# A change to a kernel

A Trainium2 kernel in Tile. Each change is traced through the code before it is run; then its result is given, and at the end why.

## The inputs

From the reference program:

~~~python
D_MODEL = 1024
BATCH = 1
SEQ = 256
DEPTH = 2
N_MIXERS = 2
N_SSM_LAYERS = (DEPTH + 1) // 2
N_ATT_LAYERS = DEPTH // 2
SSM_WIDTH = D_MODEL // 2
SSM_CH = 16
SSM_GROUPS = SSM_WIDTH // SSM_CH
SSM_STATE = 64
DT_MIN, DT_MAX = 1e-3, 1e-1
HEAD_DIM = 64
N_HEADS = D_MODEL // HEAD_DIM
N_KV_HEADS = N_HEADS // 4
KV_GROUP = N_HEADS // N_KV_HEADS
IDX_HEADS = max(4, D_MODEL // 128)
IDX_DIM = 64
TOPK_MAX = 256
Q_BLOCK = 128
ROPE_THETA = 10000.0
ATT_SPLITS = (N_HEADS * HEAD_DIM, N_KV_HEADS * HEAD_DIM, N_KV_HEADS * HEAD_DIM,
              IDX_HEADS * IDX_DIM, IDX_DIM, IDX_HEADS)
ATT_IN_COLS = sum(ATT_SPLITS)
D_FF = 4 * D_MODEL
NORM_EPS = 1e-6
DEPTH_2 = 1
SSD_EXPAND = 2
D_INNER = SSD_EXPAND * D_MODEL
SSD_HEAD_DIM = 64
SSD_HEADS = D_INNER // SSD_HEAD_DIM
SSD_GROUPS = 8
D_STATE = 128
SSD_CONV = 4
SSD_CHUNK = 128
SSD_CONV_DIM = D_INNER + 2 * SSD_GROUPS * D_STATE
SSD_NORM_GROUP = D_INNER // SSD_GROUPS
ATTN_WINDOWS = (128, 512, 2048)
ATTN_BLOCK = 128
def setup_inputs(seed=0):
    out = dict(first_inputs(seed))
    for name, value in second_inputs(seed + 1).items():
        if name != "x":
            out[name + "_2"] = value
    return out
def setup_inputs(seed=0):
    import zlib
    import numpy as np
    out = dict(_drawn_inputs(seed))
    spreads = {}
    factors = {'ssm_lam_re': 49.958,
     'norm1_g_2': 2.832,
     'ssd_conv_b_2': 8.0,
     'd_skip_2': 21.654,
     'ssd_norm_g_2': 4.318,
     'q_norm_g_2': 8.0,
     'k_norm_g_2': 8.0,
     'norm2_g_2': 3.214,
     'ffn_conv_b_2': 8.0}
    for name, (base, spread) in spreads.items():
        noise = np.random.default_rng([zlib.crc32(name.encode()), seed]).standard_normal(out[name].shape)
        drawn = base * np.exp(spread * noise) if base else spread * noise
        out[name] = __import__('jax').numpy.asarray(drawn.astype(out[name].dtype))
    for name, factor in factors.items():
        out[name] = (out[name] * factor).astype(out[name].dtype)
    return out
~~~

## The kernel

This version passes the check below. Parts that the changes do not touch are left out, as marked.

~~~python
import heapq
import math
from contextlib import ExitStack
import numpy as np
import concourse.bass as bass
import concourse.tile as tile
from concourse import mybir
from concourse._compat import with_exitstack
F32 = mybir.dt.float32
F32R = mybir.dt.float32r
I32 = mybir.dt.int32
BF16 = mybir.dt.bfloat16
AF = mybir.ActivationFunctionType
OP = mybir.AluOpType
AX = mybir.AxisListType
PSUM = bass.MemoryType.PSUM
T = 256
DM = 1024
KD = DM // 128
FF = 4096
WU = 1024
MAGIC = 12582912.0
NEG = -1e30
TAKEN = -3e38
EPS = 1e-6
# ... lines 26 to 28 left out
def kernel_body(ctx: ExitStack, tc: tile.TileContext, d: dict, out: bass.AP, stages=None):
# ... lines 30 to 32 left out
    const = ctx.enter_context(tc.tile_pool(name="const", bufs=1))
    act_p = ctx.enter_context(tc.tile_pool(name="acts", bufs=1))
    nrm_p = ctx.enter_context(tc.tile_pool(name="nrm", bufs=2))
    sm_p = ctx.enter_context(tc.tile_pool(name="sm", bufs=4))
    raw_p = ctx.enter_context(tc.tile_pool(name="raw", bufs=4))
    w_p = ctx.enter_context(tc.tile_pool(name="w", bufs=8))
    ps_mm = ctx.enter_context(tc.tile_pool(name="ps_mm", bufs=4, space=PSUM))
    ps_acc = ctx.enter_context(tc.tile_pool(name="ps_acc", bufs=2, space=PSUM))
    ident = const.tile([128, 128], F32, name="ident")
    load(ident, d["c_ident"])
    x = act_p.tile([128, 2, DM], F32, name="x")
    def load_x():
        for h in range(2):
            load(x[:, h, :], d["x"][0, h * 128:(h + 1) * 128, :])
    mhalf = const.tile([128, 8], F32, name="mhalf")
    dve.memset(mhalf, -0.5)
    xTh = act_p.tile([128, 2, KD, 128], F32R, name="xTh")
    xTl = act_p.tile([128, 2, KD, 128], F32R, name="xTl")
    HS = (slice(0, 128), slice(128, 256))
    def mm_tile():
        return ps_mm.tile([128, 512], F32, tag="mm", name="mm")
    def acc_tile():
        return ps_acc.tile([128, 1024], F32, tag="acc", name="acc")
# ... lines 56 to 58 left out
        def __init__(self, due, fn):
            self.due, self.fn, self.done = due, fn, False
        def run(self):
            if not self.done:
                self.done = True
                self.fn()
    def after(delay, fn):
        it = Later(clock[0] + delay, fn)
        clock[1] += 1
        heapq.heappush(pend, (it.due, clock[1], it))
        return it
    def tick(us):
        clock[0] += us
        while pend and pend[0][0] <= clock[0]:
            heapq.heappop(pend)[2].run()
    def need(*items):
        for it in items:
            while it is not None and not it.done:
                due, _, nx = heapq.heappop(pend)
                clock[0] = max(clock[0], due)
                nx.run()
    def split(hi, lo, src):
        act.copy(hi, src)
        dve.tensor_tensor(lo, src, hi.bitcast(F32), OP.subtract)
# ... lines 83 to 85 left out
    def room():
        wide = extra_w["pool"] is not None and stream["units"][stream["sent"]][3] in WIDE
        for p in (extra_w, base_w) if wide else (base_w,):
            if p["n"] < p["cap"]:
                return p
        return None
    def send():
        unit = stream["units"][stream["sent"]]
        src, home = unit[0], room()
# ... lines 95 to 101 left out
        raw = raw_p.tile([128, WU], F32, tag="raw", name="raw")
        hi = wp.tile([128, WU], F32R, tag="wh", name="wh")
        lo = wp.tile([128, WU], F32R, tag="wl", name="wl")
# ... lines 105 to 107 left out
    def pump():
        while stream["sent"] < len(stream["units"]) and room() is not None:
            send()
    def planned(w, r0, nr, c0, ncol):
        per = WU // ncol
        for k in range(0, nr, per):
            m = min(per, nr - k)
            yield k, m, w[(r0 + k) * 128:(r0 + k + m) * 128, c0:c0 + ncol].rearrange("(k p) n -> p k n", p=128)
    def plan(w, r0, nr, c0, ncol):
        stage = stream["stage"]
        stream["plan"].append((id(w), r0, nr, c0, ncol))
        for k, m, src in planned(w, r0, nr, c0, ncol):
            stream["units"].append([src, None, None, stage, None])
# ... lines 121 to 124 left out
        per = WU // ncol
# ... lines 126 to 135 left out
    def consumed(last):
        if last:
            stream["units"][stream["done"]][4]["n"] -= 1
            stream["done"] += 1
            pump()
    def half(t, k, h):
        return t[k][:, HS[h]] if isinstance(t, list) else t[:, h, k, :]
    def tok_mms(dst, aTh, aTl, h, units, k0=0, first=True, last=True, final=None):
        n = units[0][1].shape[1]
        cuts = [(a, min(n, a + 512)) for a in range(0, n, 512)]
        for i, (k, wh, wl, end) in enumerate(units):
            for m, (lhs, rhs) in enumerate(((aTh, wh), (aTh, wl), (aTl, wh))):
                for a, b in cuts:
                    pe.matmul(dst[:, a:b], half(lhs, k0 + k, h), rhs[:, a:b],
                              start=first and i == 0 and m == 0, stop=last and i == len(units) - 1 and m == 2)
            if (h == 1) if final is None else final:
                consumed(end)
            tick(n * 0.00127)
    def feat_mms(dst, aTh, aTl, units, c0, final=False):
        for i, (k, wh, wl, end) in enumerate(units):
            for m, (lhs, rhs) in enumerate(((wh, aTh), (wh, aTl), (wl, aTh))):
                pe.matmul(dst.rearrange("p (h t) -> p h t", h=2), lhs[:, c0:c0 + 128], rhs[:, :, k, :],
                          start=i == 0 and m == 0, stop=i == len(units) - 1 and m == 2)
            if final:
                consumed(end)
            tick(0.327)
    def gain_rows(src):
        g = nrm_p.tile([128, DM], F32, tag="gain", name="gain", bufs=2)
        load(g, src.partition_broadcast(128))
        return g
    HALVES = (slice(0, 512), slice(512, 1024))
    def row_rstd(src):
        ss = sm_p.tile([128, 3], F32, tag="ss", name="ss")
        junk = nrm_p.tile([128, 512], BF16, tag="junk", name="junk", bufs=1)
        for i, cs in enumerate(HALVES):
            act.activation(junk, src[:, cs], AF.Square, accum_out=ss[:, i:i + 1])
        dve.tensor_scalar(ss[:, 2:3], ss[:, 0:1], 1.0 / DM, EPS, OP.mult, OP.add)
        dve.scalar_tensor_tensor(ss[:, 2:3], ss[:, 1:2], 1.0 / DM, ss[:, 2:3], OP.mult, OP.add)
        r = sm_p.tile([128, 1], F32, tag="rstd", name="rstd")
        pool.tensor_tensor(r, ss[:, 2:3], mhalf[:, 0:1], OP.pow)
        return r
    def transposes(src, n=4):
        tp = mm_tile()
        for j in range(n):
            pe.transpose(tp[:, j * 128:(j + 1) * 128], src[:, j * 128:(j + 1) * 128], ident)
        clock[0] += 0.11 * n
        return tp
    def to_T(hi, lo, src, h, nk, plain=None):
        for a in range(0, nk, 4):
            tv = transposes(src[:, a * 128:(a + 4) * 128]).rearrange("p (k t) -> p k t", t=128)
            if plain is not None:
                act.copy(plain[a // 4][:, :, HS[h]], tv)
            else:
                split(hi[:, h, a:a + 4, :], lo[:, h, a:a + 4, :], tv)
    def pre_norm(h, gain, delay, plain=None):
        r = row_rstd(x[:, h, :])
        xs = nrm_p.tile([128, DM], F32, tag="xs", name="xs")
        for cs in HALVES:
            dve.scalar_tensor_tensor(xs[:, cs], x[:, h, cs], r, gain[:, cs], OP.mult, OP.mult)
        xready[h] = after(delay, lambda: to_T(xTh, xTl, xs, h, KD, plain))
    xready = [None, None]
    def post_norm(h, acc, gain):
        r = row_rstd(acc)
        t = nrm_p.tile([128, DM], F32, tag="xs", name="pn_t")
        for cs in HALVES:
            dve.scalar_tensor_tensor(t[:, cs], acc[:, cs], r, gain[:, cs], OP.mult, OP.mult)
            dve.tensor_tensor(x[:, h, cs], x[:, h, cs], t[:, cs], OP.add)
    def add_x(h, acc, scale=None):
        for cs in HALVES:
            if scale is None:
                dve.tensor_tensor(x[:, h, cs], x[:, h, cs], acc[:, cs], OP.add)
            else:
                dve.scalar_tensor_tensor(x[:, h, cs], acc[:, cs], scale, x[:, h, cs], OP.mult, OP.add)
    def relu2(mp, ps):
        r = mp.tile([128, 512], F32, tag="relu", name="relu")
        act.activation(r, ps, AF.Relu)
        dve.tensor_tensor(r, r, ps, OP.mult)
        return r
    EARLY = 2
    NC = FF // 512
    def mlp_plan(i):
        w1, w2 = W["mlp_w1"][i], W["mlp_w2"][i]
        for c in range(EARLY):
            plan(w1, 0, KD, c * 512, 512)
        for c in range(EARLY, NC):
            plan(w1, 0, KD, c * 512, 512)
            plan(w2, (c - EARLY) * 4, 4, 0, DM)
        plan(w2, (NC - EARLY) * 4, 4 * EARLY, 0, DM)
    def mlp(i, fin, hook):
        w1, w2 = W["mlp_w1"][i], W["mlp_w2"][i]
        acc = [acc_tile() for _ in range(2)]
        with tc.tile_pool(name=f"mlp{i}", bufs=2) as mp:
            def hid_tiles():
                return [mp.tile([128, 2, 4, 128], F32R, tag=t, name=t, bufs=3) for t in ("hh", "hl")]
# ... lines 230 to 262 left out
    def s5(hook):
        w_in, w_glu, w_out = d["ssm_w_in"][0], d["ssm_w_glu"][0], d["ssm_w_out"][0]
        NS = 16
        base_w["cap"] = 3
        st = ExitStack()
        pp = st.enter_context(tc.tile_pool(name="s5", bufs=1))
        rp = st.enter_context(tc.tile_pool(name="s5r", bufs=3))
        cosT = [pp.tile([128, 2, T], F32, name=f"cos{i}") for i in range(8)]
        sinT = [pp.tile([128, 2, T], F32, name=f"sin{i}") for i in range(8)]
        BT = pp.tile([128, 2, 4, 128], F32, name="BT")
        CT = pp.tile([128, 2, NS, 32], F32, name="CT")
        u = pp.tile([128, 4, T], F32, name="u")
        par = pp.tile([128, 52], F32, name="par")
        def wslot(tag):
            return w_p.tile([128, WU], F32, tag=tag, name="slot_" + tag)
        prow = sinT[7].rearrange("p e t -> p (e t)")[:16, :384].rearrange("p (j q) -> p j q", j=3)
        ldt = pp.tile([16, 2], F32, name="ldt")
        drow = pp.tile([4, 128], F32, name="drow")
        iota = pp.tile([128, T], F32, name="iota")
# ... lines 282 to 295 left out
        win = []
        for k in range(0, KD, 2):
            t = raw_p.tile([128, WU], F32, tag="raw", name="win")
# ... lines 299 to 301 left out
        halfpi = pp.tile([128, 1], F32, name="halfpi")
# ... lines 303 to 306 left out
        dve.tensor_copy(prow[:, 2, :].rearrange("s (e p) -> s e p", e=2), ldt[:, :, None].to_broadcast([16, 2, 64]))
        tp = mm_tile()
        for j in range(3):
            pe.transpose(tp[:, j * 16:(j + 1) * 16], prow[:, j, :], ident[:16, :16])
        pe.transpose(tp[:, 48:52], drow, ident[:4, :4])
        dve.tensor_copy(par, tp[:, :52])
        lr, li, ld, dsk = par[:, 0:16], par[:, 16:32], par[:, 32:48], par[:, 48:52]
        xTf = [wslot("wh").rearrange("p (k t) -> p k t", t=T), wslot("wl").rearrange("p (k t) -> p k t", t=T)]
        for h in range(2):
            pre_norm(h, g0, 0.0, xTf)
        need(*xready)
        def project(f):
            ps = mm_tile()
            for e in range(2):
                for k in range(KD):
                    pe.matmul(ps[:, e * T:(e + 1) * T], win[k][:, (f + e) * 128:(f + e + 1) * 128],
                              xTf[k // 4][:, k % 4, :], start=k == 0, stop=k == KD - 1)
            act.copy(u[:, f:f + 2], ps.rearrange("p (b t) -> p b t", t=T))
        def turn_C():
            for c in range(2):
                tp = mm_tile()
                for f4 in range(4):
                    pe.transpose(tp[:, f4 * 128:(f4 + 1) * 128], cnat[:, c, f4].rearrange("p e q -> p (e q)"), ident)
                tv = tp.rearrange("p (s e c) -> p s e c", e=2, c=16)
                for e in range(2):
                    es = slice(e * 64, (e + 1) * 64)
                    act.activation(CT[es, c, :, e * 16:(e + 1) * 16], tv[es, :, e, :], AF.Identity, scale=(1.0, -1.0)[c])
        project(0)
        sc = {}
        def s16(nm, dt=F32):
            if nm not in sc:
                sc[nm] = pp.tile([128, NS], dt, name="s_" + nm)
            return sc[nm]
        def exp_small(dst, src, nm):
            k, r, q, ki = s16("ek" + nm), s16("er" + nm), s16("eq" + nm), s16("ei" + nm, I32)
            dve.tensor_scalar(r, src, -86.0, 88.0, OP.max, OP.min)
            dve.tensor_scalar(k, r, 1.0 / math.log(2.0), MAGIC, OP.mult, OP.add)
            dve.tensor_scalar(k, k, -MAGIC, None, OP.add)
            l1 = 0.693359375
            dve.scalar_tensor_tensor(r, k, -l1, r, OP.mult, OP.add)
            dve.scalar_tensor_tensor(r, k, -(math.log(2.0) - l1), r, OP.mult, OP.add)
            dve.tensor_scalar(ki, k, 127.0, 8388608.0, OP.add, OP.mult)
            dve.tensor_scalar(q, r, 1.0 / 5040.0, None, OP.mult)
            for c in (720.0, 120.0, 24.0, 6.0, 2.0, 1.0):
                dve.scalar_tensor_tensor(q, q, 1.0 / c, r, OP.add, OP.mult)
            dve.scalar_tensor_tensor(dst, q, 1.0, ki.bitcast(F32), OP.add, OP.mult)
        mag, dt, th, lrd = s16("mag"), s16("dt"), s16("th"), s16("lrd")
# ... lines 354 to 361 left out
        for c in (c1, c2, c3):
            dve.scalar_tensor_tensor(th, q, -c, th, OP.mult, OP.add)
        f, fh, fln = s16("f"), s16("fh"), s16("fln")
        dve.tensor_scalar(f, th, 1.0 / (2 * math.pi), None, OP.mult)
        M2 = 1.5 * 2.0 ** 11
        dve.tensor_scalar(fh, f, M2, None, OP.add)
        dve.tensor_scalar(fh, fh, -M2, None, OP.add)
        dve.tensor_tensor(fln, fh, f, OP.subtract)
        S2 = 2 * math.pi * (1 - 2.0 ** -22)
        cs1, sn1, fc = s16("cs1"), s16("sn1"), s16("fc")
        dve.tensor_scalar(fc, f, 0.5, -0.5, OP.min, OP.max)
        act.activation(sn1, fc, AF.Sin, scale=S2)
        act.activation(fc, fc, AF.Abs)
        act.activation(cs1, fc, AF.Sin, scale=-S2, bias=halfpi)
        dve.tensor_tensor(lrd, lr, dt, OP.mult)
        exp_small(mag, lrd, "b")
        nr, ni, den, fr, fi, tmp = (s16(n) for n in ("nr", "ni", "den", "fr", "fi", "tmp"))
        dve.tensor_tensor(nr, mag, cs1, OP.mult)
        dve.tensor_scalar(nr, nr, -1.0, None, OP.add)
        dve.tensor_tensor(ni, mag, sn1, OP.mult)
        dve.tensor_tensor(den, lr, lr, OP.mult)
        dve.tensor_tensor(tmp, li, li, OP.mult)
# ... lines 384 to 395 left out
        for c in range(2):
            dve.tensor_tensor(b1, bnat[:, c], frb, OP.mult)
            dve.tensor_tensor(b2, bnat[:, 1 - c], fib, OP.mult)
            for e in range(2):
                es = slice(e * 64, (e + 1) * 64)
                dve.tensor_tensor(bpad[es, c, :, e, :], b1[es], b2[es], OP.subtract if c == 0 else OP.add)
        for c in range(2):
            tp = mm_tile()
            for f4 in range(4):
                pe.transpose(tp[:, f4 * 128:(f4 + 1) * 128],
                             bpad[:, c, f4 * 4:(f4 + 1) * 4].rearrange("p s e c -> p (s e c)"), ident)
            act.copy(BT[:, c], tp.rearrange("p (f q) -> p f q", q=128))
        def cols(i):
            a, s4 = divmod(i, 4)
            return [(2 * a + e) * 4 + s4 for e in range(2)]
        bus = {}
        def drive(i):
            a, s4 = divmod(i, 4)
            bu = bus[i] = acc_tile().rearrange("p (c f t) -> p c f t", c=2, f=2)
            qs = slice(s4 * 32, s4 * 32 + 32)
            for c in range(2):
                for e in range(2):
                    pe.matmul(bu[:, c, e, :], BT[qs, c, 2 * a + e, :], u[qs, 2 * a + e, :],
                              start=True, stop=True, tile_position=(s4 * 32, 0))
        drive(0)
        project(2)
        drive(1)
        turn_C()
        big = pp.tile([128, 1], F32, name="big")
        dve.memset(big, MAGIC)
        def table(i):
            A, K = cosT[i], sinT[i]
            L = rp.tile([128, 2, T], F32, tag="tab", name="tab", bufs=2)
            for e, sn in enumerate(cols(i)):
                act.activation(A[:, e], iota, AF.Identity, scale=fh[:, sn:sn + 1])
                act.activation(K[:, e], iota, AF.Identity, scale=f[:, sn:sn + 1], bias=big)
                act.activation(L[:, e], iota, AF.Identity, scale=fln[:, sn:sn + 1])
            dve.scalar_tensor_tensor(K, K, -MAGIC, A, OP.add, OP.subtract)
            dve.tensor_tensor(K, K, L, OP.add)
            dve.tensor_scalar(K, K, 0.5, -0.5, OP.min, OP.max)
            act.activation(A, K, AF.Abs)
            act.activation(sinT[i], K, AF.Sin, scale=-S2)
            act.activation(cosT[i], A, AF.Sin, scale=-S2, bias=halfpi)
        AHEAD = 3
        for i in range(AHEAD):
            table(i)
        def slots(w, n, ncol):
            o = []
            m = WU // ncol
            for k in range(0, n, m):
                t = wslot(("wh", "wl")[(k // m) % 2])
                load(t.rearrange("p (k n) -> p k n", n=ncol),
                     w[k * 128:(k + m) * 128, :].rearrange("(k p) n -> p k n", p=128))
                o += [t[:, j * ncol:(j + 1) * ncol] for j in range(m)]
            return o
        wg = slots(w_glu, 4, 512)
        wo = slots(w_out, 4, DM)
        hook()
        yps, prods = {}, {}
        def turn_in(i):
            bu, cs, sn = bus.pop(i), cosT[i], sinT[i]
            t1, t2, z1, z2, p3, p4 = prods[i] = [
                rp.tile([128, 2, T], F32, tag=f"r{n}", name=f"r{n}", bufs=2 if n in (2, 3) else 3) for n in range(6)]
            dve.tensor_tensor(t1, bu[:, 0], cs, OP.mult)
            dve.tensor_tensor(t2, bu[:, 1], sn, OP.mult)
            pool.tensor_tensor(t1, t1, t2, OP.add)
            dve.tensor_tensor(p3, bu[:, 1], cs, OP.mult)
            dve.tensor_tensor(p4, bu[:, 0], sn, OP.mult)
            pool.tensor_tensor(p3, p3, p4, OP.subtract)
        def turn_out(i):
            cs, sn = cosT[i], sinT[i]
            t1, t2, z1, z2, p3, p4 = prods[i]
            for z, t in ((z1, t1), (z2, p3)):
                for e, cn in enumerate(cols(i)):
                    dve.tensor_tensor_scan(z[:, e], mag[:, cn:cn + 1].to_broadcast([128, T]), t[:, e], 0.0,
                                           OP.mult, OP.add)
            dve.tensor_tensor(t1, z1, cs, OP.mult)
            dve.scalar_tensor_tensor(t2, z2, -1.0, sn, OP.mult, OP.mult)
            dve.tensor_tensor(p3, z1, sn, OP.mult)
            dve.tensor_tensor(p4, z2, cs, OP.mult)
            prods[i] = ((0, t1), (0, t2), (1, p3), (1, p4))
        def emit_y(i):
            a, s4 = divmod(i, 4)
            if s4 == 0:
                yps[a] = [mm_tile() for _ in range(2)]
            qs = slice(s4 * 32, s4 * 32 + 32)
            for e, cn in enumerate(cols(i)):
                for n, (c, pr) in enumerate(prods[i]):
                    pe.matmul(yps[a][e][qs, :T], CT[:, c, cn, :], pr[:, e, :], start=n == 0, stop=n == 3,
                              tile_position=(0, s4 * 32))
            if s4 == 3:
                for e in range(2):
                    f4 = 2 * a + e
                    dve.scalar_tensor_tensor(u[:, f4], u[:, f4], dsk[:, f4:f4 + 1], yps[a][e][:, :T], OP.mult, OP.add)
        def gelu(a):
            for e in range(2):
                act.activation(u[:, 2 * a + e], u[:, 2 * a + e], AF.Gelu_apprx_tanh)
        gps = []
        def glu(f4, k0):
            for k in (k0, k0 + 1):
                pe.matmul(gps[f4][:, :T], wg[k][:, f4 * 128:(f4 + 1) * 128], u[:, k, :], start=k == 0, stop=k == 3)
        turn_in(0)
        for i in range(8):
            if i + 2 < 8:
                drive(i + 2)
            if i + 1 < 8:
                turn_in(i + 1)
            if i + AHEAD < 8:
                table(i + AHEAD)
            turn_out(i)
            emit_y(i)
            if i in (5, 7):
                gelu(i == 7)
            if i == 6:
                for g in (acc_tile(), acc_tile()):
                    gps += [g[:, cs] for cs in HALVES]
            if i >= 6:
                for f4 in (2 * i - 12, 2 * i - 11):
                    glu(f4, 0)
        base_w["cap"] = 5
        pump()
        uh = [cosT[k // 2][:, k % 2] for k in range(4)]
        v = [sinT[k // 2][:, k % 2] for k in range(4)]
        for a in range(2):
            act.activation(cosT[a], u[:, 2 * a:2 * a + 2], AF.Copy, scale=0.5)
        for f4 in range(4):
            glu(f4, 2)
            act.activation(v[f4], gps[f4][:, :T], AF.Tanh, scale=0.5)
            dve.scalar_tensor_tensor(v[f4], v[f4], 1.0, uh[f4], OP.add, OP.mult)
        for h in range(2):
            acc = acc_tile()
            for k in range(4):
                for cs in HALVES:
                    pe.matmul(acc[:, cs], v[k][:, HS[h]], wo[k][:, cs], start=k == 0, stop=k == 3)
            tick(6.9)
            fin(h, acc)
        base_w["cap"] = 8
        st.close()
    def rope(dst, tmp, src, cos, sin, nh):
        cb = cos[:, None, :].to_broadcast([128, nh, 64])
        dve.tensor_tensor(dst, src, cb, OP.mult)
        for a, b in ((0, 32), (32, 0)):
            sb = sin[:, None, a:a + 32].to_broadcast([128, nh, 32])
            dve.tensor_tensor(tmp[:, :, a:a + 32], src[:, :, b:b + 32], sb, OP.mult)
        dve.tensor_tensor(dst, dst, tmp, OP.add)
    def heads(t):
        return t.rearrange("p (n e) -> p n e", e=64)
    def dsa_plan():
        w_in, w_out = W["att_w_in"][0], W["att_w_out"][0]
        for n in range(2):
            plan(w_in, 0, KD, 1536 + 292 * n, 292)
        for c0 in (1024, 0, 512):
            plan(w_in, 0, KD, c0, 512)
        plan(w_out, 0, KD, 0, DM)
    def dsa(hook):
        w_in, w_out = W["att_w_in"][0], W["att_w_out"][0]
        st = ExitStack()
        sp = st.enter_context(tc.tile_pool(name="dsa", bufs=1))
        rp = st.enter_context(tc.tile_pool(name="dsat", bufs=2))
        cosr = sp.tile([128, 2, 64], F32, name="cosr")
        sinr = sp.tile([128, 2, 64], F32, name="sinr")
        base = sp.tile([128, T], F32, name="base")
# ... lines 558 to 560 left out
        pj = sp.tile([128, 2, 584], F32, name="pj")
        wis = sp.tile([128, 2, 8], F32, name="wis")
        qiT = sp.tile([128, 2, 4, 128], F32, name="qiT")
        kiT = sp.tile([128, T], F32, name="kiT")
        bias = sp.tile([128, 2, T], F32, name="bias")
        kv = sp.tile([128, 2, 512], F32, name="kv")
        kT = sp.tile([128, 4, T], F32, name="kT")
        qT = sp.tile([128, 2, 8, 128], F32, name="qT")
        NK = (128, 256)
        ti, tk, tq, tix = {}, {}, {}, {}
        def idx_T(h, io):
# ... lines 572 to 576 left out
            sco = rp.tile([128, T], F32, tag="sco", name="sco")[:, :nk]
            def scores(j0):
# ... lines 579 to 587 left out
                for e in range(2):
                    rel = rp.tile([128, per, nk], F32, tag="PT", name="rel")
# ... lines 590 to 599 left out
            def topk(j0):
                scores(j0)
                bs = base[:, T - nk:]
                dve.scalar_tensor_tensor(sco, bs, 1e30, sco, OP.add, OP.add)
                m8 = rp.tile([128, 8], F32, tag="m8", name="m8")
                for _ in range(8):
                    dve.max(m8, sco)
                    dve.match_replace(sco, m8, sco, TAKEN)
                dve.tensor_scalar(sco, sco, TAKEN, 1e30, OP.is_equal, OP.mult)
                dve.tensor_tensor(bias[:, h, :nk], sco, bs, OP.add)
# ... lines 610 to 612 left out
                def first():
                    scores(0)
                    tix[h] = after(2.0, lambda: topk(2))
                tix[h] = after(1.5, first)
        units = [block(w_in, 0, KD, 1536 + 292 * n, 292) for n in range(2)]
        for h in range(2):
# ... lines 619 to 624 left out
            io = rp.tile([128, 10, 64], F32, tag="S", name="io")
            it = rp.tile([128, 9, 64], F32, tag="rt", name="it", bufs=1)
# ... lines 627 to 629 left out
        def tok_chunk(c0, fn):
            units = block(w_in, 0, KD, c0, 512)
            for h in range(2):
                ps = mm_tile()
                tok_mms(ps, xTh, xTl, h, units)
                fn(h, ps)
        def on_kv(h, ps):
            act.copy(kv[:, h], ps)
            kr = rp.tile([128, 4, 2, 64], F32, tag="S", name="kr")
            kt = rp.tile([128, 4, 64], F32, tag="rt", name="kt", bufs=1)
            rope(kr[:, :, 0, :], kt, heads(kv[:, h, :256]), cosr[:, h], sinr[:, h], 4)
            act.copy(kr[:, :, 1, :], kr[:, :, 0, :])
            tk[h] = after(3.0, lambda: act.copy(
                kT[:, :, HS[h]], transposes(kr.rearrange("p n a e -> p (n a e)")).rearrange("p (j t) -> p j t", t=128)))
        def on_q(n):
            def fn(h, ps):
                qr = rp.tile([128, 8, 64], F32, tag="S", name="qr")
                qt = rp.tile([128, 8, 64], F32, tag="rt", name="qt", bufs=1)
                rope(qr, qt, heads(ps), cosr[:, h], sinr[:, h], 8)
                tq[h, n] = after(3.6, lambda: act.copy(
                    qT[:, h, n * 4:n * 4 + 4],
                    transposes(qr.rearrange("p n e -> p (n e)")).rearrange("p (j t) -> p j t", t=128)))
            return fn
        oh, ol = xTh, xTl
        fins = {}
        def att(h, n):
# ... lines 656 to 661 left out
            S = rp.tile([128, 4, T], F32, tag="S", name="S")[:, :, :nk]
            mx = rp.tile([128, 4], F32, tag="mx", name="mx")
            den = rp.tile([128, 4], F32, tag="den", name="den")
# ... lines 665 to 681 left out
            def turn_P():
                PTs = []
                for s in range(nk // 128):
# ... lines 685 to 688 left out
                    PT = rp.tile([128, 2, 2, 128], F32, tag="PT", name="PT")
                    act.copy(PT, tp.rearrange("p (j e t) -> p j e t", j=2, e=2))
                    PTs.append(PT)
                def pv():
                    ops = mm_tile()
                    for s, PT in enumerate(PTs):
                        for e in range(2):
                            pe.matmul(ops[e * 64:e * 64 + 64, :256].rearrange("p (j t) -> p j t", j=2),
                                      kv[:, s, 256 + n * 64:256 + n * 64 + 64], PT[:, :, e, :],
                                      start=s == 0, stop=s == nk // 128 - 1, tile_position=(0, e * 64))
                    clock[0] += 0.5 * len(PTs)
                    split(oh[:, h, 2 * n:2 * n + 2, :], ol[:, h, 2 * n:2 * n + 2, :],
                          ops[:, :256].rearrange("p (j t) -> p j t", j=2))
                fins[h, n] = after(1.1, pv)
            fins[h, n] = after(3.2 + nk * 0.011, turn_P)
        def settle(h):
            for n in range(4):
                need(starts[h, n])
                while not fins[h, n].done:
                    need(fins[h, n])
# ... lines 709 to 722 left out
    ZC, XC, DTC, QC, KC, VC, GSC, GAC = 0, 2048, 6144, 6176, 7712, 9248, 10784, 11808
# ... lines 724 to 739 left out
        for k0 in range(0, 16, 4):
            plan(wsp, k0, 4, 0, DM)
        plan(wo, 0, KD, 0, DM)
    def mix2(hook):
        w_in, wsp, wap, wo = (W[n][0] for n in ("w_in_2", "w_ssd_proj_2", "w_attn_proj_2", "w_out_2"))
        st = ExitStack()
        lp = st.enter_context(tc.tile_pool(name="m2l", bufs=1))
        dtcs = lp.tile([128, 2, 64], F32, name="dtcs")
        csT = lp.tile([32, 2, T], F32R, name="csT")
        dec = lp.tile([128, 32], F32, name="dec")
        cwb = lp.tile([128, 5, 32], F32, name="cwb")
        sng = lp.tile([128, 16], F32, name="sng")
        dsk = lp.tile([128, 16], F32, name="dsk")
        epsc = lp.tile([128, 1], F32, name="epsc")
        dve.memset(epsc, EPS)
        ga = lp.tile([128, 2, DM], F32, name="ga")
        xp = st.enter_context(tc.tile_pool(name="m2x", bufs=34))
        xbc = [xp.tile([128, T], F32, tag="f1k", name="xbc") for _ in range(32)]
        yst = ExitStack()
        yp = yst.enter_context(tc.tile_pool(name="m2y", bufs=1))
        yah = yp.tile([128, 2, 4, 128], F32R, name="yah")
        yal = yp.tile([128, 2, 4, 128], F32R, name="yal")
        def tok_chunk(c0, fn):
            units = block(w_in, 0, KD, c0, 512)
            for h in range(2):
                ps = mm_tile()
                tok_mms(ps, xTh, xTl, h, units)
                fn(h, ps)
        def feat_chunk(c0, fn):
            units = block(w_in, 0, KD, c0, 512)
            for b in range(0, 4, 2):
                ps = mm_tile().rearrange("p (b t) -> p b t", t=T)
                for e in range(2):
                    feat_mms(ps[:, e, :], xTh, xTl, units, (b + e) * 128, b + e == 3)
                fn(b, ps)
        def dt_part():
            dtb = lp.tile([32, 2], F32, name="dtb")
# ... lines 777 to 782 left out
            dk = lp.tile([16, 2], F32, name="dk")
# ... lines 784 to 796 left out
            negA = lp.tile([32, 1], F32, name="negA")
# ... lines 798 to 817 left out
            one = lp.tile([32, 1], F32, name="one")
# ... lines 819 to 825 left out
            def turn_dt():
                tp = mm_tile()
                for c in range(2):
                    pe.transpose(tp[:, c * 64:(c + 1) * 64], dt2[:, HS[c]], ident[:64, :64])
                pe.transpose(tp[:, 128:160], last, ident[:32, :32])
                dve.tensor_copy(dtcs, tp[:, :128].rearrange("p (c k) -> p c k", c=2))
                dve.tensor_copy(dec, tp[:, 128:160])
            return after(12.0, turn_dt)
        def conv_chunk(c):
            def fn(b, ps):
                for e in range(2):
                    ft = c * 4 + b + e
                    o = xbc[ft]
                    act.activation(o, ps[:, e, :], AF.Identity, scale=cwb[:, 3, ft:ft + 1], bias=cwb[:, 4, ft:ft + 1])
                    for s in (1, 2, 3):
                        dve.scalar_tensor_tensor(o[:, s:], ps[:, e, :T - s], cwb[:, 3 - s, ft:ft + 1], o[:, s:],
                                                 OP.mult, OP.add)
                    th = cv_p.tile([128, T], F32, tag="th", name="th", bufs=1)
                    act.activation(th, o, AF.Tanh)
                    dve.scalar_tensor_tensor(o, th, 1.0, o, OP.add, OP.mult)
            feat_chunk(XC + c * 512, fn)
        ast = ExitStack()
        ap = ast.enter_context(tc.tile_pool(name="m2a", bufs=1))
        at_p = ast.enter_context(tc.tile_pool(name="m2at", bufs=2))
        cv_p = at_p
        mask = ap.tile([128, 3, 2, 128], F32, name="mask2")
        small(mask, d["c_mask2"])
        gq = ap.tile([128, 2], F32, name="gq")
# ... lines 854 to 857 left out
        def attention(rd):
            qT, kT, v, fins = live[rd]
            psum = {}
            def item(h, hp, e):
# ... lines 862 to 869 left out
                P = at_p.tile([128, 768], F32, tag="P2", name="P2")[:, :nb * 128]
                mx = at_p.tile([128, 2], F32, tag="mx2", name="mx2")
# ... lines 872 to 878 left out
                def turn_P():
                    PTs = []
                    for b0 in range(0, nb, 3):
                        tp = transposes(P[:, b0 * 128:(b0 + 3) * 128], 3)
                        PT = at_p.tile([128, 384], F32, tag="PT2", name="PT2")
# ... lines 884 to 903 left out
        def settle(fins):
            for k in list(fins):
                while not fins[k].done:
                    need(fins[k])
        for rd in range(2):
            qT = ap.tile([128, 6, T], F32, tag="qT2", name="qT2")
            kT = ap.tile([128, 6, T], F32, tag="kT2", name="kT2")
            v = ap.tile([128, 2, 3, 256], F32, tag="v2", name="v2")
            turned = []
            def proj(c0, gs, rd=rd):
                units = {g: block(w_in, 0, KD, c0 + g * 512 + rd * 256, 256) for g in gs}
                pss = {g: mm_tile().rearrange("p (h n) -> p h n", h=2) for g in gs}
                for h in range(2):
                    need(xready[h])
                    for g in gs:
                        tok_mms(pss[g][:, h], xTh, xTl, h, units[g])
                return pss
            def qk(w, g, ps, qT=qT, kT=kT):
                pv = ps.rearrange("p h (n e) -> p (h n) e", e=64)
                dst = (qT, kT)[w]
                qs = at_p.tile([128, 8, 64], F32, tag="P2", name="qs")
                ss = at_p.tile([128, 8], F32, tag="qss", name="qss")
                act.activation(qs, pv, AF.Square)
                dve.tensor_reduce(ss, qs, AX.X, OP.add)
                rr = at_p.tile([128, 8], F32, tag="qrr", name="qrr")
# ... lines 929 to 931 left out
                def turn():
                    tp = transposes(qs.rearrange("p n e -> p (n e)"))
                    act.activation(dst[:, g * 2:g * 2 + 2].rearrange("p j (h t) -> p h j t", h=2),
                                   tp.rearrange("p (h j t) -> p h j t", h=2, j=2), AF.Identity, scale=gq[:, w:w + 1])
# ... lines 936 to 956 left out
        def gate(dst, c0, n):
            tok_chunk(c0 + n * 512, lambda h, ps: act.activation(dst[:, h, HALVES[n]], ps, AF.Tanh, scale=0.5))
# ... lines 959 to 970 left out
        gp = st.enter_context(tc.tile_pool(name="m2g", bufs=1))
        gs = gp.tile([128, 2, DM], F32, name="gs")
        yh, yl = {}, {}
        sst = ExitStack()
        sp = sst.enter_context(tc.tile_pool(name="m2s", bufs=1))
        stp = sst.enter_context(tc.tile_pool(name="m2st", bufs=1))
        sel = sp.tile([32, 32], F32R, name="sel")
        act.copy(sel, ident[:32, :32])
        triT = sp.tile([128, 128], F32, name="triT")
        small(triT, d["c_triT"])
        ones = sp.tile([128, 128], F32, name="ones")
        dve.memset(ones, 1.0)
        zs, ys, nps_t, gl = {}, {}, {}, {}
        def group(g):
            BT, CT = xbc[16 + g], xbc[24 + g]
            R = acc_tile().rearrange("p (h c l) -> p h c l", h=4, c=2)
# ... lines 987 to 991 left out
            X = stp.tile([128, 2, 4, 64], F32, tag="X", name="X")
# ... lines 993 to 1004 left out
            Xd = stp.tile([128, 4, 64], F32, tag="Xd", name="Xd")
            dve.tensor_tensor(Xd, X[:, 0], dec[:, 4 * g:4 * g + 4, None].to_broadcast([128, 4, 64]), OP.mult)
            Bt = stp.tile([128, 128], F32, tag="Bt", name="Bt")
            act.copy(Bt, cb[:, 256:384])
            CB = stp.tile([128, 2, 128], F32, tag="CB", name="CB")
            dve.tensor_tensor(CB, cb[:, :256].rearrange("p (c l) -> p c l", c=2),
                              triT[:, None, :].to_broadcast([128, 2, 128]), OP.mult)
            prev = stp.tile([128, 4, 64], F32, tag="prev", name="prev")
            Ms = []
            for c in range(2):
                M = stp.tile([128, 4, 128], F32, tag=f"M{c}", name=f"M{c}")
# ... lines 1016 to 1020 left out
            E = stp.tile([128, 4, 128], F32, tag="sq", name="E")
# ... lines 1022 to 1025 left out
            def state():
                pps = mm_tile()
                pe.matmul(pps[:, :256], Bt, Xd.rearrange("p h q -> p (h q)"), start=True, stop=True)
                clock[0] += 0.45
                act.copy(prev, heads(pps[:, :256]))
                gl[g] = after(5.5, outputs)
            def outputs():
# ... lines 1033 to 1044 left out
                y = ys[g] = stp.tile([128, 2, T], F32, tag=f"y{g % 2}", name="y")
# ... lines 1046 to 1051 left out
                sq = stp.tile([128, 2, T], F32, tag="sq", name="sq")
                act.activation(sq, y, AF.Square)
                gl[g] = after(3.2, lambda: norm(sq))
            def norm(sq):
# ... lines 1056 to 1063 left out
                rs = stp.tile([128, 2, T], F32, tag="sq", name="rsd")
                act.activation(rs, nps.rearrange("p (g t) -> p g t", g=2), AF.Sqrt, scale=1.0 / 1024, bias=epsc)
                dve.reciprocal(rs, rs)
                for gg in (g - 1, g):
                    y = ys[gg]
                    dve.tensor_tensor(y, y, rs[:, gg % 2:gg % 2 + 1, :].to_broadcast([128, 2, T]), OP.mult)
                    for f2 in range(2):
                        ft = 2 * gg + f2
                        yh[ft] = xp.tile([128, T], F32R, tag="f1k", name="yh")
                        yl[ft] = xp.tile([128, T], F32R, tag="f1k", name="yl")
# ... lines 1074 to 1077 left out
        def need_z(g):
            assert g // 2 in zs
        def z_chunk(c):
            z = stp.tile([128, 4, T], F32, tag="z2", name="z2", bufs=2)
            def on_z(b, ps):
                act.activation(z[:, b:b + 2], ps, AF.Tanh, scale=0.5)
                dve.scalar_tensor_tensor(z[:, b:b + 2], z[:, b:b + 2], 1.0, ps, OP.add, OP.mult)
            feat_chunk(ZC + c * 512, on_z)
            zs[c] = z
        def wait_group(g):
            while not gl[g].done:
                need(gl[g])
# ... lines 1090 to 1111 left out
        for k0 in range(0, 16, 4):
# ... lines 1113 to 1127 left out
    NI = NFT2 // 2
    def ffn2_plan():
        wu, wd = W["w_up_2"][0], W["w_down_2"][0]
        for i in range(NI):
            for hf in range(2):
                plan(wu, 0, KD, hf * FF2 + i * 256, 256)
            if i >= EARLY:
                plan(wd, 2 * (i - EARLY), 2, 0, DM)
        plan(wd, 2 * (NI - EARLY), 2 * EARLY, 0, DM)
    def ffn2(hook):
        wu, wd = W["w_up_2"][0], W["w_down_2"][0]
        st = ExitStack()
        fp = st.enter_context(tc.tile_pool(name="ffn2", bufs=1))
        ft_p = st.enter_context(tc.tile_pool(name="ffn2t", bufs=2))
        prm = fp.tile([88, 2, 128], F32, name="prm2")
# ... lines 1143 to 1146 left out
        cwb = fp.tile([128, 4, 44], F32, name="cwb2")
        acc = [acc_tile() for _ in range(2)]
        def conv(hf, i, src):
            a = ft_p.tile([128, 2, T], F32, tag=f"cv{hf}", name=f"cv{hf}")
            for e in range(2):
                c = hf * NFT2 + 2 * i + e
                act.activation(a[:, e, :], src[:, e, :], AF.Identity, scale=cwb[:, 2, c:c + 1], bias=cwb[:, 3, c:c + 1])
                for s in (1, 2):
                    dve.scalar_tensor_tensor(a[:, e, s:], src[:, e, :T - s], cwb[:, 2 - s, c:c + 1], a[:, e, s:],
                                             OP.mult, OP.add)
            return a
        def gated(av):
            act.activation(av[0], av[0], AF.Silu)
            dve.tensor_tensor(av[0], av[0], av[1], OP.mult)
            hh = ft_p.tile([128, 2, 2, 128], F32R, tag="hh2", name="hh2", bufs=3)
            hl = ft_p.tile([128, 2, 2, 128], F32R, tag="hl2", name="hl2", bufs=3)
            split(hh, hl, av[0].rearrange("p b (h t) -> p h b t", h=2))
            return hh, hl
        early = [[block(wu, 0, KD, hf * FF2 + i * 256, 256) for hf in range(2)] for i in range(EARLY)]
        pre = [fp.tile([128, 4, T], F32, name=f"pre{i}") for i in range(EARLY)]
# ... lines 1167 to 1171 left out
        for h in range(2):
            need(xready[h])
            for i in range(EARLY):
# ... lines 1175 to 1177 left out
                tk = ft_p.tile([128, 512], F32, tag="tk", name="tk")
                act.copy(tk, ps)
                def turn(h=h, i=i, tk=tk):
                    act.copy(pre[i][:, :, HS[h]], transposes(tk).rearrange("p (b t) -> p b t", t=128))
                    if h == 1:
                        hid[i] = gated([conv(hf, i, pre[i][:, 2 * hf:2 * hf + 2]) for hf in range(2)])
                hdl[i, h] = after(1.4, turn)
        def down(p):
            units = block(wd, 2 * p, 2, 0, DM)
            for h in range(2):
                tok_mms(acc[h], *hid[p], h, units, 0, p == 0, False)
# ... lines 1189 to 1207 left out
    WIDE = ("mlp0", "dsa", "mlp1", "ffn2")
    order = ["s5", "mlp0", "dsa", "mlp1", "mix2", "ffn2"]
    todo = [s for s in order if stages is None or s in stages]
    W = {n: [d[n][j] for j in range(d[n].shape[0])] for n in (
# ... lines 1212 to 1225 left out
    def fin(h, acc):
        name, nxt = now["name"], now["next"]
        if name in post_g:
            post_norm(h, acc, now["post"])
        else:
            add_x(h, acc, 0.5 if name == "mix2" else None)
        if nxt:
            pre_norm(h, now["pre"], 9.5 if name in post_g else 6.0)
        else:
            nc.sync.dma_start(out[0, HS[h], :], x[:, h, :])
    def hook():
        if now["name"] in post_g:
            now["post"] = gain_rows(post_g[now["name"]])
        if now["next"]:
            now["pre"] = gain_rows(pre_g[now["next"]])
# ... lines 1241 to 1246 left out
    for i, name in enumerate(todo):
        now.update(name=name, next=todo[i + 1] if i + 1 < len(todo) else None)
        if name in WIDE:
            if wx is None:
                wx = ExitStack()
                extra_w["pool"] = wx.enter_context(tc.tile_pool(name="wx" + name, bufs=extra_w["cap"]))
# ... lines 1253 to 1258 left out
def _constants():
    t = np.arange(128)
    c = {"c_ident": np.eye(128), "c_iota": np.tile(np.arange(T), (128, 1))}
# ... lines 1262 to 1277 left out
_INS = ["x", "norm_g", "mlp_w1", "mlp_w2", "ssm_w_in", "ssm_lam_re", "ssm_lam_im", "ssm_log_dt", "ssm_b_re", "ssm_b_im",
# ... lines 1279 to 1282 left out
def kernel(**inputs):
# ... lines 1284 to 1290 left out
    for name, a in data.items():
        arrays[f"in_{name}_dram"] = a
        aps[name] = nc.dram_tensor(f"in_{name}_dram", a.shape, mybir.dt.from_np(a.dtype), kind="ExternalInput").ap()
    out = nc.dram_tensor("out_0_dram", (1, T, DM), F32, kind="ExternalOutput").ap()
# ... lines 1295 to 1299 left out
~~~

## The check

Each version is built for the chip and then run in the instruction-level simulator with its race detector on. The run must end, and the outputs must be finite and agree with the reference within bounds. A version can fail by a data race, a semaphore race, a deadlock, NaN or inf, wrong values, a read of memory that it has not written, or a refusal by the build. The simulator fills memory that was never written with NaN and refuses most reads of bytes that still belong to an earlier tile. Tile gives a tile its slot at its first write; tiles of one tag take their slots in the order in which the code first writes them, while other ready work may be reordered; a deadlock over slots is found when the kernel is built.

## Change 1, to the kernel above

~~~diff
--- before.py
+++ after.py
@@ -164,11 +164,12 @@
         load(g, src.partition_broadcast(128))
         return g
     HALVES = (slice(0, 512), slice(512, 1024))
+    squared = [None]
     def row_rstd(src):
         ss = sm_p.tile([128, 3], F32, tag="ss", name="ss")
         junk = nrm_p.tile([128, 512], BF16, tag="junk", name="junk", bufs=1)
         for i, cs in enumerate(HALVES):
-            act.activation(junk, src[:, cs], AF.Square, accum_out=ss[:, i:i + 1])
+            squared[0] = act.activation(junk, src[:, cs], AF.Square, accum_out=ss[:, i:i + 1])
         dve.tensor_scalar(ss[:, 2:3], ss[:, 0:1], 1.0 / DM, EPS, OP.mult, OP.add)
         dve.scalar_tensor_tensor(ss[:, 2:3], ss[:, 1:2], 1.0 / DM, ss[:, 2:3], OP.mult, OP.add)
         r = sm_p.tile([128, 1], F32, tag="rstd", name="rstd")
@@ -317,11 +318,10 @@
         need(*xready)
         def project(f):
             ps = mm_tile()
-            for e in range(2):
-                for k in range(KD):
-                    pe.matmul(ps[:, e * T:(e + 1) * T], win[k][:, (f + e) * 128:(f + e + 1) * 128],
-                              xTf[k // 4][:, k % 4, :], start=k == 0, stop=k == KD - 1)
-            act.copy(u[:, f:f + 2], ps.rearrange("p (b t) -> p b t", t=T))
+            for k in range(KD):
+                pe.matmul(ps[:, :T], win[k][:, f * 128:(f + 1) * 128], xTf[k // 4][:, k % 4, :],
+                          start=k == 0, stop=k == KD - 1)
+            act.copy(u[:, f], ps[:, :T])
         def turn_C():
             for c in range(2):
                 tp = mm_tile()
@@ -370,9 +370,10 @@
         S2 = 2 * math.pi * (1 - 2.0 ** -22)
         cs1, sn1, fc = s16("cs1"), s16("sn1"), s16("fc")
         dve.tensor_scalar(fc, f, 0.5, -0.5, OP.min, OP.max)
-        act.activation(sn1, fc, AF.Sin, scale=S2)
-        act.activation(fc, fc, AF.Abs)
-        act.activation(cs1, fc, AF.Sin, scale=-S2, bias=halfpi)
+        with tc.issue_after(squared[0].ins):
+            act.activation(sn1, fc, AF.Sin, scale=S2)
+            act.activation(fc, fc, AF.Abs)
+            act.activation(cs1, fc, AF.Sin, scale=-S2, bias=halfpi)
         dve.tensor_tensor(lrd, lr, dt, OP.mult)
         exp_small(mag, lrd, "b")
         nr, ni, den, fr, fi, tmp = (s16(n) for n in ("nr", "ni", "den", "fr", "fi", "tmp"))
@@ -405,40 +406,49 @@
                 pe.transpose(tp[:, f4 * 128:(f4 + 1) * 128],
                              bpad[:, c, f4 * 4:(f4 + 1) * 4].rearrange("p s e c -> p (s e c)"), ident)
             act.copy(BT[:, c], tp.rearrange("p (f q) -> p f q", q=128))
-        def cols(i):
-            a, s4 = divmod(i, 4)
-            return [(2 * a + e) * 4 + s4 for e in range(2)]
+        def rows(i, e):
+            s4 = i % 2 * 2 + e
+            return s4, slice(s4 * 32, s4 * 32 + 32)
         bus = {}
         def drive(i):
-            a, s4 = divmod(i, 4)
             bu = bus[i] = acc_tile().rearrange("p (c f t) -> p c f t", c=2, f=2)
-            qs = slice(s4 * 32, s4 * 32 + 32)
             for c in range(2):
                 for e in range(2):
-                    pe.matmul(bu[:, c, e, :], BT[qs, c, 2 * a + e, :], u[qs, 2 * a + e, :],
+                    s4, qs = rows(i, e)
+                    pe.matmul(bu[:, c, e, :], BT[qs, c, i // 2, :], u[qs, i // 2, :],
                               start=True, stop=True, tile_position=(s4 * 32, 0))
         drive(0)
+        drive(1)
+        project(1)
+        turn_C()
         project(2)
-        drive(1)
-        turn_C()
+        project(3)
         big = pp.tile([128, 1], F32, name="big")
         dve.memset(big, MAGIC)
-        def table(i):
+        def table(i, lean):
             A, K = cosT[i], sinT[i]
-            L = rp.tile([128, 2, T], F32, tag="tab", name="tab", bufs=2)
-            for e, sn in enumerate(cols(i)):
+            for e in range(2):
+                sn = 2 * i + e
                 act.activation(A[:, e], iota, AF.Identity, scale=fh[:, sn:sn + 1])
-                act.activation(K[:, e], iota, AF.Identity, scale=f[:, sn:sn + 1], bias=big)
-                act.activation(L[:, e], iota, AF.Identity, scale=fln[:, sn:sn + 1])
+                if lean:
+                    act.activation(K[:, e], iota, AF.Identity, scale=f[:, sn:sn + 1], bias=big)
+                else:
+                    dve.tensor_scalar(K[:, e], iota, f[:, sn:sn + 1], MAGIC, OP.mult, OP.add)
             dve.scalar_tensor_tensor(K, K, -MAGIC, A, OP.add, OP.subtract)
-            dve.tensor_tensor(K, K, L, OP.add)
+            if lean:
+                for e in range(2):
+                    act.activation(A[:, e], iota, AF.Identity, scale=fln[:, 2 * i + e:2 * i + e + 1])
+                dve.tensor_tensor(K, K, A, OP.add)
+            else:
+                for e in range(2):
+                    dve.scalar_tensor_tensor(K[:, e], iota, fln[:, 2 * i + e:2 * i + e + 1], K[:, e], OP.mult, OP.add)
             dve.tensor_scalar(K, K, 0.5, -0.5, OP.min, OP.max)
             act.activation(A, K, AF.Abs)
             act.activation(sinT[i], K, AF.Sin, scale=-S2)
             act.activation(cosT[i], A, AF.Sin, scale=-S2, bias=halfpi)
-        AHEAD = 3
+        AHEAD = 6
         for i in range(AHEAD):
-            table(i)
+            table(i, False)
         def slots(w, n, ncol):
             o = []
             m = WU // ncol
@@ -466,33 +476,33 @@
             cs, sn = cosT[i], sinT[i]
             t1, t2, z1, z2, p3, p4 = prods[i]
             for z, t in ((z1, t1), (z2, p3)):
-                for e, cn in enumerate(cols(i)):
-                    dve.tensor_tensor_scan(z[:, e], mag[:, cn:cn + 1].to_broadcast([128, T]), t[:, e], 0.0,
-                                           OP.mult, OP.add)
+                for e in range(2):
+                    dve.tensor_tensor_scan(z[:, e], mag[:, 2 * i + e:2 * i + e + 1].to_broadcast([128, T]), t[:, e],
+                                           0.0, OP.mult, OP.add)
             dve.tensor_tensor(t1, z1, cs, OP.mult)
             dve.scalar_tensor_tensor(t2, z2, -1.0, sn, OP.mult, OP.mult)
             dve.tensor_tensor(p3, z1, sn, OP.mult)
             dve.tensor_tensor(p4, z2, cs, OP.mult)
             prods[i] = ((0, t1), (0, t2), (1, p3), (1, p4))
         def emit_y(i):
-            a, s4 = divmod(i, 4)
-            if s4 == 0:
-                yps[a] = [mm_tile() for _ in range(2)]
-            qs = slice(s4 * 32, s4 * 32 + 32)
-            for e, cn in enumerate(cols(i)):
+            f4 = i // 2
+            if i % 2 == 0:
+                yps[f4] = mm_tile()
+            for e in range(2):
+                s4, qs = rows(i, e)
                 for n, (c, pr) in enumerate(prods[i]):
-                    pe.matmul(yps[a][e][qs, :T], CT[:, c, cn, :], pr[:, e, :], start=n == 0, stop=n == 3,
+                    pe.matmul(yps[f4][qs, :T], CT[:, c, 2 * i + e, :], pr[:, e, :], start=n == 0, stop=n == 3,
                               tile_position=(0, s4 * 32))
-            if s4 == 3:
-                for e in range(2):
-                    f4 = 2 * a + e
-                    dve.scalar_tensor_tensor(u[:, f4], u[:, f4], dsk[:, f4:f4 + 1], yps[a][e][:, :T], OP.mult, OP.add)
-        def gelu(a):
-            for e in range(2):
-                act.activation(u[:, 2 * a + e], u[:, 2 * a + e], AF.Gelu_apprx_tanh)
+            if i % 2 == 1:
+                dve.scalar_tensor_tensor(u[:, f4], u[:, f4], dsk[:, f4:f4 + 1], yps[f4][:, :T], OP.mult, OP.add)
+        def gelu(f4):
+            act.activation(u[:, f4], u[:, f4], AF.Gelu_apprx_tanh)
+            act.activation(uh[f4], u[:, f4], AF.Copy, scale=0.5)
         gps = []
-        def glu(f4, k0):
-            for k in (k0, k0 + 1):
+        uh = [cosT[k // 2][:, k % 2] for k in range(4)]
+        v = [sinT[k // 2][:, k % 2] for k in range(4)]
+        def glu(k):
+            for f4 in range(4):
                 pe.matmul(gps[f4][:, :T], wg[k][:, f4 * 128:(f4 + 1) * 128], u[:, k, :], start=k == 0, stop=k == 3)
         turn_in(0)
         for i in range(8):
@@ -501,25 +511,21 @@
             if i + 1 < 8:
                 turn_in(i + 1)
             if i + AHEAD < 8:
-                table(i + AHEAD)
+                table(i + AHEAD, True)
             turn_out(i)
-            emit_y(i)
-            if i in (5, 7):
-                gelu(i == 7)
-            if i == 6:
+            if i == 7:
                 for g in (acc_tile(), acc_tile()):
                     gps += [g[:, cs] for cs in HALVES]
-            if i >= 6:
-                for f4 in (2 * i - 12, 2 * i - 11):
-                    glu(f4, 0)
+                for k in range(3):
+                    glu(k)
+            emit_y(i)
+            if i >= 3 and i % 2 == 1:
+                for f4 in ((0, 1) if i == 3 else (i // 2,)):
+                    gelu(f4)
         base_w["cap"] = 5
         pump()
-        uh = [cosT[k // 2][:, k % 2] for k in range(4)]
-        v = [sinT[k // 2][:, k % 2] for k in range(4)]
-        for a in range(2):
-            act.activation(cosT[a], u[:, 2 * a:2 * a + 2], AF.Copy, scale=0.5)
+        glu(3)
         for f4 in range(4):
-            glu(f4, 2)
             act.activation(v[f4], gps[f4][:, :T], AF.Tanh, scale=0.5)
             dve.scalar_tensor_tensor(v[f4], v[f4], 1.0, uh[f4], OP.add, OP.mult)
         for h in range(2):
~~~

### Trace

1. Hunks in order.
- `row_rstd` keeps the last Square instruction in `squared[0]`.
- `project(f)` makes one block `u[:, f]` from `ps[:, :T]`, tag "mm".
- The three activations for `sn1`, `fc`, `cs1` go under `tc.issue_after(squared[0].ins)`.
- `cols` becomes `rows(i, e)`; `drive(i)` takes block `i // 2` and two row tiles `s4 = i % 2 * 2 + e` into one "acc" tile; the calls become `drive(0)`, `drive(1)`, `project(1)`, `turn_C()`, `project(2)`, `project(3)`.
- `table(i, lean)` drops tag "tab", reuses `A` as scratch, moves work to VectorE; `AHEAD = 6`.
- `turn_out` reads `mag[:, 2*i+e]`; `emit_y` uses one "mm" tile per `f4`; `gelu(f4)` also writes `uh[f4]` in `cosT`; `glu(k)` runs over four `gps`.
- Main loop: `gps` allocation and `glu(0..2)` at i = 7, new `gelu` points, `glu(3)` after the loop.

2. `issue_after`. `squared[0]` is the second Square of `pre_norm(1, ...)`, traced earlier. That Square reads `x` and writes `junk`, `ss`; it depends on none of `sn1`, `fc`, `cs1`. The edge points backwards in program order on ScalarE, so no cycle forms.

3. `project`. Eight matmuls, k = 0..7, accumulate into 256 fp32 columns of one bank, `start=k == 0`. `project(0)` writes `u[:, 0]`, which `drive(0)` and `drive(1)` read (`i // 2 = 0`). `drive(2)` at loop trip 0 needs `u[:, 1]`; `drive(7)` needs `u[:, 3]`. All four projections come before the loop.

4. State index. `BT[:, c, f4, :]` is the transpose of `bpad[:, c, f4*4:(f4+1)*4]` flattened as `(s e c)`, so rows `s4*32..s4*32+31` of block f4 belong to state column `f4*4 + s4`. New code: f4 = i // 2, s4 = (i % 2)*2 + e, column = 4*(i//2) + 2*(i%2) + e = 2i + e. Trip i = 0 gives 0, 1; i = 3 gives f4 = 1, s4 = 2, 3, columns 6, 7; i = 7 gives 14, 15. `table`, `mag` and `CT[:, c, 2*i+e, :]` use the same 2i + e, so the arithmetic agrees.

5. Bank layout of `bu`. `acc_tile()` is `[128, 1024]` fp32, 4096 bytes per partition, two banks of 2048 bytes. The view `"p (c f t) -> p c f t", c=2, f=2` gives t = 256:
- `bu[:, 0, 0]` bytes 0..1023, first bank; `bu[:, 0, 1]` bytes 1024..2047, first bank.
- `bu[:, 1, 0]` bytes 2048..3071, second bank; `bu[:, 1, 1]` bytes 3072..4095, second bank.
Each output spans all 128 partitions, since `BT[qs, c, f4, :]` has 128 columns, so every quadrant of the bank is written.

6. Row tiles in `drive(0)`. The loops issue, back to back on TensorE:
- c = 0, e = 0: s4 = 0, `tile_position=(0, 0)`, first bank.
- c = 0, e = 1: s4 = 1, `tile_position=(32, 0)`, first bank.
- c = 1, e = 0: `(0, 0)`, second bank; c = 1, e = 1: `(32, 0)`, second bank.
`drive(1)` does the same with rows 64 and 96; `drive(7)` again with 64 and 96. In the passing version s4 depended on i alone, so all four matmuls of one tile shared one row tile.

7. Can two different row tiles write one bank at once? The Trainium skill, page "TensorE: Matmul & The Clock Gate", states that matmuls in distinct row groups run concurrently, starting about 4 ns apart; program order fixes start and end order, not exclusion. The Trainium skill, page "PSUM — Partial Sum Buffer", states that different row tiles may not access one bank at the same time, that software must synchronise them, and that two such writes into one bank and quadrant raise the collision error at four or more columns. Here each writes 256 columns. What orders the pair? The byte ranges 0..1023 and 1024..2047 are disjoint, so there is no write-after-write on data. Both are on TensorE, where Tile gives two instructions queue order only, and both outputs are slices of the single tile `bus[i]`. No semaphore, manual dependency or other instruction lies between the two `pe.matmul` calls. This is a PSUM bank conflict, first at `drive(0)`, c = 0, and in each of the 16 (i, c) pairs.

8. Written bits in `drive`. Each matmul has `start=True, stop=True`; the second clears bits over the bank but not the first's data, and nothing accumulates afterwards. No value fault arises from the flags.

9. `table`. Non-lean: K = iota·f + MAGIC, then (K − MAGIC) − A, then + iota·fln, the same terms as before. Operands are SBUF fp32 with a pointer scalar and an immediate, legal on VectorE. Lean: `A` is read by `scalar_tensor_tensor(K, K, -MAGIC, A, ...)` before ScalarE overwrites it with iota·fln; Tile tracks that write-after-read on `cosT[i]`. Tables 0..5 precede the loop; 6 and 7 come at trips 0 and 1, ahead of `turn_in(6)` at trip 5. `prow` in `sinT[7]` is consumed by the early transposes before `table(7)`.

10. `emit_y`. Trip 0 writes partitions 0..31 and 32..63 of `yps[0]`, trip 1 writes 64..95 and 96..127. These are column tiles `(0, s4*32)` on one row tile, each group in its own quadrant with `start=n == 0`. All 128 partitions are written before the read at odd i.

11. `gelu` and `uh`. Trip 3: `gelu(0)`, `gelu(1)` write `cosT[0]`, last read in `turn_out(0)`. Trip 5: `gelu(2)` writes `cosT[1][:, 0]`, last read in `turn_out(1)`. Trip 7: `gelu(3)`. Each follows the skip add on `u[:, f4]` (trips 1, 3, 5, 7), and each follows the last `drive` on that block: `drive(7)` is traced at trip 5, before `emit_y(7)`.

12. `glu` and slots. `gps[f4]` are four separate banks, one group each, k = 0 with `start`, k = 3 with `stop` after `gelu(3)`. The two "acc" slots are released by `turn_in(6)` and `turn_in(7)` (trips 5, 6), before the allocation at trip 7. `drive(2)` waits for `turn_in(0)`, which needs `table(0)` only. Tag "mm" has four slots and at most one long-lived `yps` at a time. No slot cycle shows. SBUF shrinks by the "tab" tag. Lines 282 to 306 and 354 to 395 are partly left out and are not guessed at.

13. Weighing. Indices, flags, reuse of `cosT` and slots all close on printed lines. One fault remains, present on every schedule: consecutive matmuls from row tiles 0 and 32 (or 64 and 96) write the same bank and quadrants of `bus[i]` with nothing but queue order between them. It is met at the first `drive(0)`, before any output exists. The forecast is a data race in the form of a PSUM bank conflict.

Verdict before the run: it fails with a data race (chance of passing: 12 in 100).

### Result

The version failed with a data race.

~~~text
PsumBankConflict: PSUM bank conflict (core 0): PE WRITE(acc_312) and the earlier PE WRITE(acc_312) both use PSUM bank 4, partitions 0-31, and nothing orders them: the earlier instruction is PE instruction #33 and engine PE is only synchronized with PE instructions through #32. PSUM collision: two Tensor Engine matmuls from different row tiles (stationary operands at SBUF partitions 0 and 32, tiling mode 32x128) write the same PSUM bank quadrant (partitions 0-127 and 0-127) without ordering. The PE array runs different row tiles of one tiling mode concurrently; on trn2 this is NRT error 1004 (PSUM_COLLISION) at 4 or more fp32 columns per matmul and silently wrong sums at 1-2 columns.
Prior Instruction I-313 :  PE Matmult wait:S[Activation_49]>=32 out=[dt.float32@acc_312_set:[[1024, 128], [1, 256]]] in=[dt.float32@u_110_set:[[1024, 32], [1, 256]], dt.float32@BT_108_set:[[1024, 32], [1, 128]]] start_tensor_calc=True stop_tensor_calc=True tile_size=(32, 128) tile_position=(0, 0) 
Current Instruction I-314 :  PE Matmult out=[dt.float32@acc_312_set+256:[[1024, 128], [1, 256]]] in=[dt.float32@u_110_set+32768:[[1024, 32], [1, 256]], dt.float32@BT_108_set+32768:[[1024, 32], [1, 128]]] start_tensor_calc=True stop_tensor_calc=True tile_size=(32, 128) tile_position=(32, 0) 
~~~

## Trying a fix

Step 7 found this. `acc_312` is `bus[0]`; I-313 is its c = 0, e = 0 matmul at `tile_position=(0, 0)`, I-314 is e = 1 at `(32, 0)`, offset `+256` in bank 4. A repair must give each row tile its own bank; the `drive` view does that.

~~~diff
--- before.py
+++ after.py
@@ -412,5 +412,5 @@
         bus = {}
         def drive(i):
-            bu = bus[i] = acc_tile().rearrange("p (c f t) -> p c f t", c=2, f=2)
+            bu = bus[i] = acc_tile().rearrange("p (f c t) -> p c f t", c=2, f=2)
             for c in range(2):
                 for e in range(2):
~~~

Index e now steps 512 columns, so one row tile fills the first bank and the other the second; c shares a bank on one row tile. `turn_in` keeps its indices, but `bu[:, 0]` and `bu[:, 1]` become strided reads over both banks, tracked by Tile. Slot reuse still waits for those reads, and sizes do not change. The remaining risk is a later fault in `emit_y` or `gelu` that the early stop hid; a pass is likely. Chance of passing: 88 in 100.

The patched version passed the check.

The run confirms that separate banks for e = 0 and e = 1 clear the conflict; the patched version was not run on a chip. The patch cures the fault and takes back nothing of the change. It gives up one overlap: reads of `bu[:, 0]` now touch both banks, so they can no longer run beside the c = 1 matmuls of the same tile. Separate banks are not the only repair, as the try's "must" had it: an explicit order between the matmuls of the two row tiles would also meet the rule. The printed code shows no second place to mend.

## Why change 1 failed

The rule is in the message and in the Trainium skill, page "PSUM — Partial Sum Buffer": different row tiles must not write one bank at the same time. The message counts the clash per bank quadrant, and here every output spans all 128 partitions, so the two meet in all four quadrants. In the original kernel `divmod(i, 4)` gave all four matmuls of a tile one row tile, so queue order was enough. At 256 columns per matmul a trn2 chip would raise error 1004 (skill page and message agree; not run on a chip).

The trace in hindsight. Steps 5 to 7 decided it, and these points of them hold: the bank layout, the two row tiles issued back to back, and the rule with the missing order. The patched version differs from the failing one in the view alone, so its pass shows that, in the simulator, no further fault lay behind the conflict. Step 4 rested in part on left-out lines, which likely define `bpad`, `bnat` and `cnat`; step 12 declared that gap.

To carry over. When a change lets the row part of `tile_position` vary between matmuls into one PSUM tile, work out the bank of each output slice. Different row tiles of one tiling mode that write the same quadrant need different banks or an explicit order, and disjoint columns of one bank are not enough.
